# Decoder layer: gated recurrence, forgetting attention, cross-attention and squared-ReLU MLP

A Trainium2 kernel in Tile, and a series of changes to it. Each change is traced through the code, then its result is given.

The kernel runs one layer for 512 tokens of width 1024, with straight-line Python loops over token blocks, heads, column panels and eight MLP groups. `load_next` streams weight panels through `wrp`, `whp` and `wlp`, splitting each into a float32r high part and a remainder, and `gemm_fm` and `gemm_tm` form each product from three matmuls into PSUM. `norm_T` puts the gain-scaled, transposed input into `hn_hi` and `hn_lo`, while the per-token factors `r0` and `rbc` are applied after the projections. The scalar and vector engines evacuate PSUM into pooled SBUF tiles, gpsimd builds masks, biases and small statistics, and DMAs come from the sync, scalar and gpsimd queues. Tile orders all of this through the tracked reads and writes of each tile and through the slot counts of the tagged pools.

## The inputs

The reference program's inputs, by name, type and shape:

~~~text
x: float32 [1, 512, 1024]
mem: float32 [1, 256, 1024]
norm_mix_g: float32 [1, 1024]
w_in: float32 [1, 1024, 3592]
fox_f_bias: float32 [1, 8]
hgrn_lb_logits: float32 [2, 512]
hgrn_norm_g: float32 [1, 128]
w_out: float32 [1, 1024, 1024]
norm_x_g: float32 [1, 1024]
norm_mem_g: float32 [1, 1024]
w_xq: float32 [1, 1024, 1024]
w_xkv: float32 [1, 1024, 2048]
w_xo: float32 [1, 1024, 1024]
norm_ff_g: float32 [1, 1024]
w1: float32 [1, 1024, 4096]
w2: float32 [1, 4096, 1024]
final_norm_g: float32 [1024]
~~~

## The kernel

This version passes the check below.

~~~python
from contextlib import ExitStack
import concourse.bass as bass
import concourse.tile as tile
from concourse import mybir
from concourse._compat import with_exitstack
from concourse.masks import make_identity
F32 = mybir.dt.float32
R = mybir.dt.float32r
U8 = mybir.dt.uint8
AF = mybir.ActivationFunctionType
ALU = mybir.AluOpType
AX = mybir.AxisListType
P = 128
S = 512
NT = S // P
D = 1024
KC = D // P
M = 256
WT = 256
FH = 8
FD = 64
DFF = 4096
HG = 512
EPS = 1e-6
NEG = -3.0e38
@with_exitstack
def emit(
    ctx: ExitStack,
    tc: tile.TileContext,
    x: bass.AP,
    mem: bass.AP,
    norm_mix_g: bass.AP,
    w_in: bass.AP,
    fox_f_bias: bass.AP,
    hgrn_lb_logits: bass.AP,
    hgrn_norm_g: bass.AP,
    w_out: bass.AP,
    norm_x_g: bass.AP,
    norm_mem_g: bass.AP,
    w_xq: bass.AP,
    w_xkv: bass.AP,
    w_xo: bass.AP,
    norm_ff_g: bass.AP,
    w1: bass.AP,
    w2: bass.AP,
    final_norm_g: bass.AP,
    out: bass.AP,
):
    nc = tc.nc
    te, ve, ac, gp = nc.tensor, nc.vector, nc.scalar, nc.gpsimd
    x, mem, w_in, w_out = x[0], mem[0], w_in[0], w_out[0]
    w_xq, w_xkv, w_xo, w1, w2 = w_xq[0], w_xkv[0], w_xo[0], w1[0], w2[0]
    out = out[0]
    cp = ctx.enter_context(tc.tile_pool(name="cp", bufs=1))
    wrp = ctx.enter_context(tc.tile_pool(name="wrp", bufs=3))
    whp = ctx.enter_context(tc.tile_pool(name="whp", bufs=2))
    wlp = ctx.enter_context(tc.tile_pool(name="wlp", bufs=2))
    ap_ = ctx.enter_context(tc.tile_pool(name="ap", bufs=4))
    s4p = ctx.enter_context(tc.tile_pool(name="s4p", bufs=12))
    k4p = ctx.enter_context(tc.tile_pool(name="k4p", bufs=4))
    q2p = ctx.enter_context(tc.tile_pool(name="q2p", bufs=4))
    t3p = ctx.enter_context(tc.tile_pool(name="t3p", bufs=2))
    t2p = ctx.enter_context(tc.tile_pool(name="t2p", bufs=8))
    s3p = ctx.enter_context(tc.tile_pool(name="s3p", bufs=3))
    smp = ctx.enter_context(tc.tile_pool(name="smp", bufs=24))
    drp = ctx.enter_context(tc.tile_pool(name="drp", bufs=1, space=bass.MemoryType.DRAM))
    mmp = ctx.enter_context(tc.tile_pool(name="mmp", bufs=3, space=bass.MemoryType.PSUM))
    pvp = ctx.enter_context(tc.tile_pool(name="pvp", bufs=1, space=bass.MemoryType.PSUM))
    scp = ctx.enter_context(tc.tile_pool(name="scp", bufs=2, space=bass.MemoryType.PSUM))
    trp = ctx.enter_context(tc.tile_pool(name="trp", bufs=2, space=bass.MemoryType.PSUM))
    def act_tile(name):
        return ap_.tile([P, KC, S], R, tag="act", name=name)
    def s4(shape, name, dt=F32):
        return s4p.tile([P] + shape, dt, tag="s4", name=name)
    def k4(shape, name, dt=F32):
        return k4p.tile([P] + shape, dt, tag="k4", name=name)
    def q2(name):
        return q2p.tile([P, S], R, tag="q2", name=name)
    def t3(name):
        return t3p.tile([P, S], F32, tag="t3", name=name)
    def t2(name, dt=F32, shape=(S,)):
        return t2p.tile([P] + list(shape), dt, tag="t2", name=name)
    def sm(n, name):
        if n > 8:
            return s3p.tile([P, n], F32, tag="s3", name=name, padded_shape=[P, 32])
        return smp.tile([P, n], F32, tag="sm", name=name, padded_shape=[P, 8])
    def mm(name, shape=(S,)):
        return mmp.tile([P] + list(shape), F32, tag="mm", name=name)
    def pvt(name):
        return pvp.tile([P, S], F32, tag="pv", name=name)
    def sc(name, shape=(S,)):
        return scp.tile([P] + list(shape), F32, tag="sc", name=name)
    def tr(name, shape=(S,)):
        return trp.tile([P] + list(shape), F32, tag="tr", name=name)
    def f(a):
        return a.bitcast(F32)
    def panel(w, n0):
        return [(slice(0, WT), w[:, n0 : n0 + WT].rearrange("(k p) n -> p k n", p=P))]
    specs = []
    for n0 in (2056, 2312, 1544, 1800, 2568, 2824, 3080, 3336, 1024, 1280):
        specs.append(panel(w_in, n0))
    for p in range(4):
        specs.append(
            [
                (slice(0, P), w_in[:, p * P : (p + 1) * P].rearrange("(k p) n -> p k n", p=P)),
                (slice(P, 2 * P), w_in[:, 512 + p * P : 512 + (p + 1) * P].rearrange("(k p) n -> p k n", p=P)),
            ]
        )
    for j in (4, 5, 6, 7, 0, 1, 2, 3):
        specs.append(panel(w_xkv, j * WT))
    for w in (w_out, w_xq, w_xo):
        for j in range(4):
            specs.append(panel(w, j * WT))
    NG = DFF // HG
    for g in range(NG):
        for j in range(2):
            specs.append(panel(w1, g * HG + j * WT))
        for j in range(2):
            specs.append([(None, w2[g * HG : (g + 1) * HG, j * S : (j + 1) * S].rearrange("(k p) n -> p k n", p=P))])
    stream = []
    state = {"used": 0}
    def load_next():
        i = len(stream)
        if i >= len(specs):
            return
        spec = specs[i]
        wide = spec[0][0] is None
        shape = [P, 4, S] if wide else [P, KC, WT]
        hi = whp.tile(shape, R, tag="wh", name=f"wh{i}")
        lo = wlp.tile(shape, R, tag="wl", name=f"wl{i}")
        for q in range(2):
            nk = shape[1] // 2
            ks = slice(q * nk, (q + 1) * nk)
            raw = wrp.tile([P, nk, shape[2]], F32, tag="wr", name=f"wr{i}{q}")
            for sl, src in spec:
                nc.sync.dma_start(raw if wide else raw[:, :, sl], src[:, ks, :])
            ac.activation(hi[:, ks, :], raw, AF.Copy)
            ve.tensor_tensor(lo[:, ks, :], raw, f(hi[:, ks, :]), ALU.subtract)
        stream.append((hi, lo))
    def next_panel():
        while len(stream) < min(state["used"] + 2, len(specs)):
            load_next()
        r = stream[state["used"]]
        state["used"] += 1
        return r
    def chunk(t, k, sl):
        if isinstance(t, list):
            n = KC // len(t)
            return t[k // n][:, k % n, sl]
        return t[:, k, sl]
    def gemm_fm(ps, wt, col, ahi, alo, n=S, order=range(KC)):
        whi, wlo = wt
        sl = slice(col, col + P)
        for n_, k in enumerate(order):
            hi, lo = chunk(ahi, k, slice(0, n)), chunk(alo, k, slice(0, n))
            te.matmul(ps, whi[:, k, sl], hi, start=n_ == 0, stop=False)
            te.matmul(ps, whi[:, k, sl], lo, start=False, stop=False)
            te.matmul(ps, wlo[:, k, sl], hi, start=False, stop=n_ == KC - 1)
    def gemm_tm(ps, wt, ahi, alo, tb, nk=KC):
        whi, wlo = wt
        sl = slice(tb * P, (tb + 1) * P)
        for k in range(nk):
            hi, lo = chunk(ahi, k, sl), chunk(alo, k, sl)
            te.matmul(ps, hi, whi[:, k, :], start=k == 0, stop=False)
            te.matmul(ps, hi, wlo[:, k, :], start=False, stop=False)
            te.matmul(ps, lo, whi[:, k, :], start=False, stop=k == nk - 1)
    ident = cp.tile([P, P], F32, name="ident")
    make_identity(nc, ident)
    xt = {}
    def load_x(eng, ch, tp):
        t = s4([2, S], f"xt{ch}{tp}")
        eng.dma_start(t, x[tp * 2 * P : (tp + 1) * 2 * P, ch * S : (ch + 1) * S].rearrange("(t p) n -> p t n", p=P))
        xt[ch, tp] = t
    load_x(nc.sync, 0, 0)
    load_x(ac, 0, 1)
    g_mix = cp.tile([P, KC], F32, name="g_mix")
    gp.dma_start(g_mix, norm_mix_g[0].rearrange("(k p) -> p k", p=P))
    rows = t2("rows", F32, (P,))[0:33, :]
    gp.dma_start(rows[25:33, :], hgrn_lb_logits.rearrange("r (k p) -> (r k) p", p=P))
    gp.dma_start(rows[0:8, :], norm_x_g[0].rearrange("(k p) -> k p", p=P))
    gp.dma_start(rows[8:16, :], norm_mem_g[0].rearrange("(k p) -> k p", p=P))
    gp.dma_start(rows[16:24, :], norm_ff_g[0].rearrange("(k p) -> k p", p=P))
    gp.dma_start(rows[24:25, :], hgrn_norm_g)
    mhalf = cp.tile([P, 8], F32, name="mhalf")
    ve.memset(mhalf, -0.5)
    ones = cp.tile([P, 1], F32, name="ones")
    ve.memset(ones, 1.0)
    def rstd_of(ms, n, name, r=None):
        e = sm(n, name + "e")
        gp.tensor_scalar(e, ms, 1.0, EPS, op0=ALU.mult, op1=ALU.add)
        if r is None:
            r = sm(n, name)
        gp.tensor_tensor(r, e, mhalf[:, 0:n], op=ALU.pow)
        return r
    def norm_rows(t, name):
        junk = s4([D], name + "j")
        ms = sm(1, name + "m")
        ac.activation(junk, t, AF.Square, scale=1.0 / 32.0, accum_out=ms)
        r = rstd_of(ms, 1, name + "r")
        ve.tensor_scalar(t, t, r, None, op0=ALU.mult)
    def norm_T(src, g, hi, lo, n, name):
        for c in range(KC):
            ps = tr(f"{name}t{c}", (n,))
            for tb in range(n // P):
                te.transpose(ps[:, tb * P : (tb + 1) * P], src(tb, c), ident)
            hc, lc = chunk(hi, c, slice(0, n)), chunk(lo, c, slice(0, n))
            ac.activation(hc, ps, AF.Identity, scale=g[:, c : c + 1])
            ve.scalar_tensor_tensor(lc, ps, g[:, c : c + 1], f(hc), op0=ALU.mult, op1=ALU.subtract)
    hn_hi, hn_lo = act_tile("hn_hi"), act_tile("hn_lo")
    load_next()
    load_x(ac, 1, 0)
    load_x(ac, 1, 1)
    fb = cp.tile([P, FH], F32, name="fb")
    gp.dma_start(fb, fox_f_bias[0].partition_broadcast(P))
    wff = cp.tile([P, KC, FH], F32, name="wff")
    gp.dma_start(wff, w_in[:, 1536:1544].rearrange("(k p) n -> p k n", p=P))
    norm_T(lambda tb, c: xt[c // 4, tb // 2][:, tb % 2, (c % 4) * P : (c % 4 + 1) * P], g_mix, hn_hi, hn_lo, S, "xn")
    gps = tr("gps", (33,))
    te.transpose(gps, rows, ident[0:33, 0:33])
    gv = cp.tile([P, 33], F32, name="gv")
    ve.tensor_copy(gv, gps)
    g_x, g_mem, g_ff, g_h = gv[:, 0:8], gv[:, 8:16], gv[:, 16:24], gv[:, 24:25]
    ms0 = sm(8, "ms0")
    for ch in range(2):
        for tb in range(NT):
            junk = t2(f"x0j{ch}{tb}")
            ac.activation(junk, xt[ch, tb // 2][:, tb % 2, :], AF.Square, scale=1.0 / 32.0, accum_out=ms0[:, ch * NT + tb : ch * NT + tb + 1])
    ve.tensor_tensor(ms0[:, 0:NT], ms0[:, 0:NT], ms0[:, NT : 2 * NT], ALU.add)
    r0 = cp.tile([P, NT], F32, name="r0")
    rstd_of(ms0[:, 0:NT], NT, "r0", r0)
    pb = tr("rbc")
    for tb in range(NT):
        te.matmul(pb[:, tb * P : (tb + 1) * P], r0[:, tb : tb + 1].to_broadcast([P, P]), ident, start=True, stop=True)
    rbc = cp.tile([P, S], F32, name="rbc")
    ve.tensor_copy(rbc, pb)
    lmx = sm(4, "lmx")
    ve.tensor_tensor(lmx, gv[:, 25:29], gv[:, 29:33], ALU.max)
    le = cp.tile([P, 2, 4], F32, name="le")
    ve.tensor_tensor(le, gv[:, 25:33].rearrange("p (r k) -> p r k", r=2), lmx.unsqueeze(1).to_broadcast([P, 2, 4]), ALU.subtract)
    ac.activation(le, le, AF.Exp)
    lden = sm(4, "lden")
    ve.tensor_tensor(lden, le[:, 0, :], le[:, 1, :], ALU.add)
    ve.reciprocal(lden, lden)
    lb = cp.tile([P, 4], F32, name="lb")
    ve.tensor_tensor(lb, le[:, 0, :], lden, ALU.mult)
    oml = cp.tile([P, 4], F32, name="oml")
    ve.tensor_scalar(oml, lb, -1.0, 1.0, op0=ALU.mult, op1=ALU.add)
    mlev = (1, 2, 4, 8, 16, 32, 64)
    mkf = t2("mkf", F32, (7, 64))
    gp.memset(mkf, 1.0)
    for li, m in enumerate(mlev):
        v = mkf[:, li, :].rearrange("p (b m) -> p b m", m=m)
        nb = 64 // m
        gp.affine_select(out=v, in_=v, compare_op=ALU.is_ge, fill=0.0, base=0, pattern=[[-2 * m, nb], [0, m]], channel_multiplier=1)
        gp.affine_select(out=v, in_=v, compare_op=ALU.is_ge, fill=0.0, base=m - 1, pattern=[[2 * m, nb], [0, m]], channel_multiplier=-1)
    mku = cp.tile([P, 7, 64], U8, name="mku")
    ve.tensor_copy(mku, mkf)
    uo = cp.tile([P, S], F32, name="uo")
    gp.memset(uo, 1.0)
    gp.affine_select(out=uo[:, 0:P], in_=uo[:, 0:P], compare_op=ALU.is_ge, fill=0.0, base=0, pattern=[[1, P]], channel_multiplier=-1)
    Fg, Qg, Kg, Ag = [], [], [], []
    for hp in range(2):
        Fg.append(s4([2, S], f"F{hp}"))
        Qg.append(s4([2, S], f"Q{hp}"))
        Kg.append(s4([2, S], f"K{hp}"))
        Ag.append(s4([8, P], f"A{hp}"))
    for hp in range(2):
        wt = next_panel()
        for j in range(2):
            h = 2 * hp + j
            ps = mm(f"gf{h}")
            gemm_fm(ps, wt, j * P, hn_hi, hn_lo)
            sg = t2(f"sg{h}")
            ve.tensor_tensor(sg, ps, rbc, ALU.mult)
            ac.activation(sg, sg, AF.Sigmoid)
            ve.tensor_scalar(Fg[hp][:, j, :], sg, oml[:, h : h + 1], lb[:, h : h + 1], op0=ALU.mult, op1=ALU.add)
            ve.tensor_scalar(Kg[hp][:, j, :], Fg[hp][:, j, :], -1.0, 1.0, op0=ALU.mult, op1=ALU.add)
    for hp in range(2):
        wt = next_panel()
        for j in range(2):
            ps = mm(f"gq{2 * hp + j}")
            gemm_fm(ps, wt, j * P, hn_hi, hn_lo)
            ve.tensor_tensor(Qg[hp][:, j, :], ps, rbc, ALU.mult)
            ac.activation(Qg[hp][:, j, :], Qg[hp][:, j, :], AF.Silu)
    for hp in range(2):
        F_, Q_, K_, A_ = Fg[hp], Qg[hp], Kg[hp], Ag[hp]
        for j in range(2):
            ps = sc(f"dg{hp}{j}", (4, P))
            for c in range(NT):
                cs = slice(c * P, (c + 1) * P)
                te.matmul(ps[:, c, :], K_[:, j, cs], Q_[:, j, cs], start=True, stop=True)
            ve.tensor_tensor(A_[:, 4 * j : 4 * j + 4, :], ps, ident.unsqueeze(1).to_broadcast([P, 4, P]), ALU.mult)
        qf = Q_.rearrange("p h t -> p (h t)")
        kf = K_.rearrange("p h t -> p (h t)")
        ff = F_.rearrange("p h t -> p (h t)")
        ve.tensor_tensor(qf, qf, ff, ALU.mult)
        for li, m in enumerate(mlev):
            nb = 64 // m
            ps = sc(f"lv{hp}{m}", (8, 64))
            for j in range(2):
                for c in range(NT):
                    cs = slice(c * P, (c + 1) * P)
                    te.matmul(
                        ps[:, 4 * j + c, :].rearrange("p (b m) -> p b m", m=m),
                        K_[:, j, cs],
                        Q_[:, j, cs].rearrange("p (b two m) -> p b two m", two=2, m=m)[:, :, 1, :],
                        start=True,
                        stop=True,
                    )
            ve.copy_predicated(
                A_.rearrange("p h (b two m) -> p h b two m", two=2, m=m)[:, :, :, 1, :],
                mku[:, li, :].rearrange("p (b m) -> p b m", m=m).unsqueeze(1).to_broadcast([P, 8, nb, m]),
                ps.rearrange("p h (b m) -> p h b m", m=m),
            )
            qv = qf.rearrange("p (b two m) -> p b two m", two=2, m=m)
            kv = kf.rearrange("p (b two m) -> p b two m", two=2, m=m)
            fv = ff.rearrange("p (b two m) -> p b two m", two=2, m=m)
            bshape = [P, 1024 // (2 * m), m]
            ve.tensor_tensor(qv[:, :, 1, :], qv[:, :, 1, :], fv[:, :, 0, 0:1].to_broadcast(bshape), ALU.mult)
            ve.tensor_tensor(kv[:, :, 0, :], kv[:, :, 0, :], fv[:, :, 1, 0:1].to_broadcast(bshape), ALU.mult)
            ve.tensor_tensor(fv[:, :, 0, 0:1], fv[:, :, 0, 0:1], fv[:, :, 1, 0:1], ALU.mult)
    wffs = k4([KC, P], "wffs", R)
    gp.memset(f(wffs), 0.0)
    ac.activation(wffs[:, :, 0:FH], wff, AF.Copy)
    ve.tensor_tensor(wffs[:, :, FH : 2 * FH], wff, f(wffs[:, :, 0:FH]), ALU.subtract)
    pz = sc("pz")
    for k in range(KC):
        te.matmul(pz, wffs[:, k, :], hn_hi[:, k, :], start=k == 0, stop=False)
        te.matmul(pz, wffs[:, k, :], hn_lo[:, k, :], start=False, stop=k == KC - 1)
    z16 = t2("z16")
    ve.tensor_tensor(z16[0:16, :], pz[0:16, :], rbc[0:16, :], ALU.mult)
    sel = cp.tile([16, FH], F32, name="sel")
    ve.tensor_tensor(sel, ident[0:16, 0:FH], ident[0:16, FH : 2 * FH], ALU.add)
    pzt = tr("pzt", (NT, FH))
    for tb in range(NT):
        te.matmul(pzt[:, tb, :], z16[0:16, tb * P : (tb + 1) * P], sel, start=True, stop=True)
    z = sm(32, "z")
    z3 = z.rearrange("p (t h) -> p t h", h=FH)
    ve.tensor_tensor(z3, pzt, fb.unsqueeze(1).to_broadcast([P, NT, FH]), ALU.add)
    za = sm(32, "za")
    ac.activation(za, z, AF.Abs)
    ac.activation(za, za, AF.Exp, scale=-1.0)
    ac.activation(za, za, AF.Ln, bias=1.0)
    lf = sm(32, "lf")
    ve.scalar_tensor_tensor(lf, z, 0.0, za, op0=ALU.min, op1=ALU.subtract)
    lf3 = lf.rearrange("p (t h) -> p t h", h=FH)
    pF = tr("pF")
    for sb in range(NT):
        te.matmul(pF[0:FH, sb * P : S], lf3[:, sb, :], uo[:, 0 : S - sb * P], start=sb == 0, stop=sb == NT - 1)
    Fr = t2("Fr")
    ve.tensor_copy(Fr[0:FH, :], pF[0:FH, :])
    Fd = drp.tile([FH, S], F32, name="Fd")
    gp.dma_start(Fd, Fr[0:FH, :])
    pFt = tr("pFt", (NT, FH))
    for tb in range(NT):
        te.transpose(pFt[:, tb, :], Fr[0:FH, tb * P : (tb + 1) * P], ident[0:FH, 0:FH])
    Ft = cp.tile([P, NT, FH], F32, name="Ft")
    ve.tensor_copy(Ft, pFt)
    def proj_tm(dst, n0, func, name):
        wt = next_panel()
        for tp in range(2):
            ps = mm(f"{name}{n0}{tp}", (2, WT))
            for j in range(2):
                gemm_tm(ps[:, j, :], wt, hn_hi, hn_lo, 2 * tp + j)
            for j in range(2):
                tb = 2 * tp + j
                ac.activation(dst[tp][:, j, n0 : n0 + WT], ps[:, j, :], func, scale=r0[:, tb : tb + 1])
    iv = [s4([2, S], f"iv{t}") for t in range(2)]
    gg = [s4([2, S], f"gg{t}") for t in range(2)]
    for n0 in (0, WT):
        proj_tm(iv, n0, AF.Identity, "gi")
    for n0 in (0, WT):
        proj_tm(gg, n0, AF.Silu, "gg")
    mx_hi, mx_lo = act_tile("mx_hi"), act_tile("mx_lo")
    St = None
    for c in range(NT):
        cs = slice(c * P, (c + 1) * P)
        it = iv[c // 2][:, c % 2, :].rearrange("p (h v) -> p h v", v=P)
        gt = gg[c // 2][:, c % 2, :].rearrange("p (h v) -> p h v", v=P)
        po = sc(f"po{c}", (4, P))
        for h in range(4):
            te.matmul(po[:, h, :], Ag[h // 2][:, (h % 2) * 4 + c, :], it[:, h, :], start=True, stop=c == 0)
            if c > 0:
                te.matmul(po[:, h, :], Qg[h // 2][:, h % 2, cs], St[:, h, :], start=False, stop=True)
        if c < NT - 1:
            pk = tr(f"pk{c}", (4, P))
            for h in range(4):
                te.transpose(pk[:, h, :], Kg[h // 2][:, h % 2, cs], ident)
            kt = t2(f"kt{c}", F32, (4, P))
            ac.activation(kt, pk, AF.Copy)
            pst = sc(f"pst{c}", (4, P))
            for h in range(4):
                te.matmul(pst[:, h, :], kt[:, h, :], it[:, h, :], start=True, stop=True)
            Sn = t2(f"S{c}", F32, (4, P))
            if c == 0:
                ve.tensor_copy(Sn, pst)
            else:
                for h in range(4):
                    ve.scalar_tensor_tensor(
                        Sn[:, h, :], St[:, h, :], Fg[h // 2][:, h % 2, c * P : c * P + 1], pst[:, h, :], op0=ALU.mult, op1=ALU.add
                    )
            St = Sn
        hs = sm(4, f"hs{c}")
        for h in range(4):
            j = t2(f"hj{c}{h}", F32, (P,))
            ac.activation(j, po[:, h, :], AF.Square, scale=128.0 ** -0.5, accum_out=hs[:, h : h + 1])
        hr = rstd_of(hs, 4, f"hr{c}")
        rec = t2(f"rec{c}", F32, (4, P))
        for h in range(4):
            ve.scalar_tensor_tensor(rec[:, h, :], po[:, h, :], hr[:, h : h + 1], gt[:, h, :], op0=ALU.mult, op1=ALU.mult)
        pr = tr(f"pr{c}", (4, P))
        for h in range(4):
            te.transpose(pr[:, h, :], rec[:, h, :], ident)
        ac.activation(mx_hi[:, 4:8, cs], pr, AF.Identity, scale=g_h)
        ve.scalar_tensor_tensor(mx_lo[:, 4:8, cs], pr, g_h, f(mx_hi[:, 4:8, cs]), op0=ALU.mult, op1=ALU.subtract)
    mt = []
    for t in range(2):
        m_ = s4([D], f"mt{t}")
        gp.dma_start(m_, mem[t * P : (t + 1) * P, :])
        norm_rows(m_, f"m{t}")
        mt.append(m_)
    me_hi = [s4([4, M], f"meh{t}", R) for t in range(2)]
    me_lo = [s4([4, M], f"mel{t}", R) for t in range(2)]
    norm_T(lambda tb, c: mt[tb][:, c * P : (c + 1) * P], g_mem, me_hi, me_lo, M, "mn")
    fvt = [s4([2, S], f"fv{t}") for t in range(2)]
    for n0 in (0, WT):
        proj_tm(fvt, n0, AF.Identity, "fv")
    for p in range(4):
        wt = next_panel()
        qh, ql = q2(f"qh{p}"), q2(f"ql{p}")
        ps = mm(f"pq{p}")
        gemm_fm(ps, wt, 0, hn_hi, hn_lo)
        qs = t3(f"qs{p}")
        ve.scalar_tensor_tensor(qs, ps, 0.125, rbc, op0=ALU.mult, op1=ALU.mult)
        ac.activation(qh, qs, AF.Copy)
        ve.tensor_tensor(ql, qs, f(qh), ALU.subtract)
        kh, kl = k4([2, S], f"kh{p}", R), k4([2, S], f"kl{p}", R)
        for t in (kh, kl):
            gp.memset(f(t[64:128, 0, :]), 0.0)
            gp.memset(f(t[0:64, 1, :]), 0.0)
        ps = mm(f"pk{p}")
        gemm_fm(ps, wt, P, hn_hi, hn_lo)
        ks = t3(f"ks{p}")
        ve.tensor_tensor(ks, ps, rbc, ALU.mult)
        for j in range(2):
            r = slice(64 * j, 64 * j + 64)
            ac.activation(kh[r, j, :], ks[r, :], AF.Copy)
            ve.tensor_tensor(kl[r, j, :], ks[r, :], f(kh[r, j, :]), ALU.subtract)
        nF = []
        for j in range(2):
            h = 2 * p + j
            n = t2(f"nF{h}")
            gp.dma_start(n, Fd[h, :].partition_broadcast(P))
            nF.append(n)
        pv = pvt(f"pv{p}")
        for tb in range(NT):
            ts_ = slice(tb * P, (tb + 1) * P)
            n = (tb + 1) * P
            pts = []
            for j in range(2):
                h = 2 * p + j
                ps = sc(f"ps{h}{tb}")
                te.matmul(ps[:, 0:n], qh[:, ts_], kh[:, j, 0:n], start=True, stop=False)
                te.matmul(ps[:, 0:n], qh[:, ts_], kl[:, j, 0:n], start=False, stop=False)
                te.matmul(ps[:, 0:n], ql[:, ts_], kh[:, j, 0:n], start=False, stop=True)
                bi = t2(f"bi{h}{tb}")
                gp.tensor_scalar(bi[:, 0:n], nF[j][:, 0:n], -1.0, Ft[:, tb, h : h + 1], op0=ALU.mult, op1=ALU.add)
                gp.affine_select(
                    out=bi[:, ts_], in_=bi[:, ts_], compare_op=ALU.is_ge, fill=NEG, base=0, pattern=[[-1, P]], channel_multiplier=1
                )
                pr_ = t2(f"pr{h}{tb}")
                mx = sm(1, f"mx{h}{tb}")
                ve.tensor_tensor_reduce(
                    out=pr_[:, 0:n], in0=ps[:, 0:n], in1=bi[:, 0:n], scale=1.0, scalar=NEG, op0=ALU.add, op1=ALU.max, accum_out=mx
                )
                ve.tensor_scalar(mx, mx, -1.0, None, op0=ALU.mult)
                den = sm(1, f"dn{h}{tb}")
                ac.activation(pr_[:, 0:n], pr_[:, 0:n], AF.Exp, bias=mx, accum_out=den)
                ve.reciprocal(den, den)
                ve.tensor_scalar(pr_[:, 0:n], pr_[:, 0:n], den, None, op0=ALU.mult)
                pt = tr(f"pt{h}{tb}")
                for sb in range(tb + 1):
                    ss = slice(sb * P, (sb + 1) * P)
                    te.transpose(pt[:, ss], pr_[:, ss], ident)
                pts_ = t2(f"pts{h}{tb}")
                if j == 0:
                    ac.activation(pts_[:, 0:n], pt[:, 0:n], AF.Copy)
                else:
                    ve.tensor_copy(pts_[:, 0:n], pt[:, 0:n])
                pts.append(pts_)
            for sb in range(tb + 1):
                ss = slice(sb * P, (sb + 1) * P)
                for j in range(2):
                    h = 2 * p + j
                    te.matmul(
                        pv[64 * j : 64 * j + 64, ts_],
                        fvt[sb // 2][:, sb % 2, h * FD : (h + 1) * FD],
                        pts[j][:, ss],
                        start=sb == 0,
                        stop=sb == tb,
                    )
        ac.activation(mx_hi[:, p, :], pv, AF.Copy)
        ve.tensor_tensor(mx_lo[:, p, :], pv, f(mx_hi[:, p, :]), ALU.subtract)
    xvh = [s4([D], f"xvh{t}", R) for t in range(2)]
    xvl = [s4([D], f"xvl{t}", R) for t in range(2)]
    for j in range(4):
        wt = next_panel()
        ps = mm(f"xv{j}", (2, WT))
        for t in range(2):
            gemm_tm(ps[:, t, :], wt, me_hi, me_lo, t)
            js = slice(j * WT, (j + 1) * WT)
            ac.activation(xvh[t][:, js], ps[:, t, :], AF.Copy)
            ve.tensor_tensor(xvl[t][:, js], ps[:, t, :], f(xvh[t][:, js]), ALU.subtract)
    kTh, kTl = [], []
    for j in range(4):
        wt = next_panel()
        kT = k4([2, 2, M], f"kT{j}", R)
        a, b = kT[:, 0], kT[:, 1]
        ps = mm(f"xk{j}", (2, M))
        for i in range(2):
            gemm_fm(ps[:, i, :], wt, i * P, me_hi, me_lo, M)
        ac.activation(a, ps, AF.Copy)
        ve.tensor_tensor(b, ps, f(a), ALU.subtract)
        kTh.append(a)
        kTl.append(b)
    hT = []
    xr = []
    for tb in range(NT):
        t = s4([D], f"xr{tb}")
        gp.dma_start(t, x[tb * P : (tb + 1) * P, :])
        xr.append(t)
    for c in range(KC):
        if c % 2 == 0:
            hT.append(s4([2, S], f"hT{c // 2}"))
        ps = tr(f"xrt{c}")
        for tb in range(NT):
            te.transpose(ps[:, tb * P : (tb + 1) * P], xr[tb][:, c * P : (c + 1) * P], ident)
        ac.activation(hT[c // 2][:, c % 2, :], ps, AF.Copy)
    def hTc(c):
        return hT[c // 2][:, c % 2, :]
    def residual(src_hi, src_lo, g, dst_hi, dst_lo, name, after=None, order=range(KC)):
        ssq = t2(name + "ssq")
        for jp in range(4):
            wt = next_panel()
            for i in range(2):
                c = 2 * jp + i
                ps = mm(f"{name}{c}")
                gemm_fm(ps, wt, i * P, src_hi, src_lo, order=order)
                hc = hTc(c)
                ve.tensor_tensor(hc, hc, ps, ALU.add)
                ac.activation(dst_hi[:, c, :], hc, AF.Identity, scale=g[:, c : c + 1])
                ve.scalar_tensor_tensor(dst_lo[:, c, :], hc, g[:, c : c + 1], f(dst_hi[:, c, :]), op0=ALU.mult, op1=ALU.subtract)
                if c == 0:
                    gp.tensor_tensor(ssq, hc, hc, op=ALU.mult)
                else:
                    sq = t2(f"{name}sq{c}")
                    gp.tensor_tensor(sq, hc, hc, op=ALU.mult)
                    gp.tensor_tensor(ssq, ssq, sq, op=ALU.add)
                if after is not None:
                    after(c)
        pm = tr(name + "pm", (NT,))
        for tb in range(NT):
            te.matmul(pm[:, tb : tb + 1], ssq[:, tb * P : (tb + 1) * P], ones, start=True, stop=True)
        ms = sm(NT, name + "ms")
        ve.tensor_scalar(ms, pm, 1.0 / D, None, op0=ALU.mult)
        return ms
    x1_hi, x1_lo = act_tile("x1_hi"), act_tile("x1_lo")
    ms1 = residual(mx_hi, mx_lo, g_x, x1_hi, x1_lo, "wo", order=(4, 5, 6, 7, 0, 1, 2, 3))
    r1 = rstd_of(ms1, NT, "r1")
    r16 = sm(NT, "r16")
    gp.tensor_scalar(r16, r1, 1.0 / 16.0, 0.0, op0=ALU.mult, op1=ALU.add)
    o_hi, o_lo = act_tile("o_hi"), act_tile("o_lo")
    for h in range(4):
        wt = next_panel()
        qx = []
        for i in range(2):
            ps = mm(f"xq{h}{i}")
            gemm_fm(ps, wt, i * P, x1_hi, x1_lo)
            a, b = q2(f"xqh{h}{i}"), q2(f"xql{h}{i}")
            ac.activation(a, ps, AF.Copy)
            ve.tensor_tensor(b, ps, f(a), ALU.subtract)
            qx.append((a, b))
        pts = [tr(f"xpt{h}{mc}") for mc in range(2)]
        for tp in range(2):
            ps = sc(f"xs{h}{tp}", (2, M))
            for j in range(2):
                tb = 2 * tp + j
                ts_ = slice(tb * P, (tb + 1) * P)
                for i in range(2):
                    a, b = qx[i]
                    kh_, kl_ = kTh[h][:, i, :], kTl[h][:, i, :]
                    te.matmul(ps[:, j, :], a[:, ts_], kh_, start=i == 0, stop=False)
                    te.matmul(ps[:, j, :], a[:, ts_], kl_, start=False, stop=False)
                    te.matmul(ps[:, j, :], b[:, ts_], kh_, start=False, stop=i == 1)
            mx = sm(2, f"xm{h}{tp}")
            ve.tensor_reduce(mx, ps, AX.X, ALU.max)
            nm = sm(2, f"xn{h}{tp}")
            ve.scalar_tensor_tensor(nm, mx, -1.0, r16[:, 2 * tp : 2 * tp + 2], op0=ALU.mult, op1=ALU.mult)
            den = sm(2, f"xd{h}{tp}")
            pr_ = t2(f"xp{h}{tp}", F32, (2, M))
            for j in range(2):
                tb = 2 * tp + j
                ac.activation(
                    pr_[:, j, :], ps[:, j, :], AF.Exp, bias=nm[:, j : j + 1], scale=r16[:, tb : tb + 1], accum_out=den[:, j : j + 1]
                )
            ve.reciprocal(den, den)
            for j in range(2):
                tb = 2 * tp + j
                ve.tensor_scalar(pr_[:, j, :], pr_[:, j, :], den[:, j : j + 1], None, op0=ALU.mult)
                for mc in range(2):
                    te.transpose(pts[mc][:, tb * P : (tb + 1) * P], pr_[:, j, mc * P : (mc + 1) * P], ident)
        pth, ptl = s4([2, S], f"pth{h}", R), s4([2, S], f"ptl{h}", R)
        for mc in range(2):
            ac.activation(pth[:, mc, :], pts[mc], AF.Copy)
            ve.tensor_tensor(ptl[:, mc, :], pts[mc], f(pth[:, mc, :]), ALU.subtract)
        for vb in range(2):
            c = 2 * h + vb
            vs = slice(c * P, (c + 1) * P)
            ps = pvt(f"xo{c}")
            for mc in range(2):
                te.matmul(ps, xvh[mc][:, vs], pth[:, mc, :], start=mc == 0, stop=False)
                te.matmul(ps, xvh[mc][:, vs], ptl[:, mc, :], start=False, stop=False)
                te.matmul(ps, xvl[mc][:, vs], pth[:, mc, :], start=False, stop=mc == 1)
            ac.activation(o_hi[:, c, :], ps, AF.Copy)
            ve.tensor_tensor(o_lo[:, c, :], ps, f(o_hi[:, c, :]), ALU.subtract)
    acc = [s4([D], f"acc{tb}") for tb in range(NT)]
    def to_tok(c):
        ps = tr(f"ht{c}")
        for tb in range(NT):
            te.transpose(ps[:, tb * P : (tb + 1) * P], hTc(c)[:, tb * P : (tb + 1) * P], ident)
        for tb in range(NT):
            d, s_ = acc[tb][:, c * P : (c + 1) * P], ps[:, tb * P : (tb + 1) * P]
            if tb % 2 == 0:
                ac.activation(d, s_, AF.Copy)
            else:
                ve.tensor_copy(d, s_)
    x2_hi, x2_lo = act_tile("x2_hi"), act_tile("x2_lo")
    ms2 = residual(o_hi, o_lo, g_ff, x2_hi, x2_lo, "xw", after=to_tok)
    rs2 = cp.tile([P, NT], F32, name="rs2")
    ve.tensor_scalar(rs2, ms2, EPS, None, op0=ALU.add)
    ve.reciprocal(rs2, rs2)
    gfin = k4([D], "gfin")
    gp.dma_start(gfin, final_norm_g.partition_broadcast(P))
    def mlp_down(g, hid, wt, half, tb):
        whi, wlo = wt
        ts_ = slice(tb * P, (tb + 1) * P)
        ps = mm(f"y{g}{half}{tb}")
        for k in range(4):
            te.matmul(ps, hid[k][:, 0, ts_], whi[:, k, :], start=k == 0, stop=False)
            te.matmul(ps, hid[k][:, 0, ts_], wlo[:, k, :], start=False, stop=False)
            te.matmul(ps, hid[k][:, 1, ts_], whi[:, k, :], start=False, stop=k == 3)
        a = acc[tb][:, half * S : (half + 1) * S]
        ve.scalar_tensor_tensor(a, ps, rs2[:, tb : tb + 1], a, op0=ALU.mult, op1=ALU.add)
    def final_norm(tb):
        o = k4([2, S], f"fo{tb}")
        a = acc[tb].rearrange("p (h n) -> p h n", h=2)
        ms = sm(2, f"fm{tb}")
        for half in range(2):
            ac.activation(o[:, half, :], a[:, half, :], AF.Square, scale=1.0 / 32.0, accum_out=ms[:, half : half + 1])
        e = sm(1, f"fe{tb}")
        gp.tensor_tensor(e, ms[:, 0:1], ms[:, 1:2], op=ALU.add)
        r = rstd_of(e, 1, f"fr{tb}")
        for half in range(2):
            hs_ = slice(half * S, (half + 1) * S)
            ve.scalar_tensor_tensor(o[:, half, :], a[:, half, :], r, gfin[:, hs_], op0=ALU.mult, op1=ALU.mult)
            (nc.sync, ac)[half].dma_start(out[tb * P : (tb + 1) * P, hs_], o[:, half, :])
    for g in range(NG):
        hid = []
        for jp in range(2):
            wt = next_panel()
            for i in range(2):
                ps = mm(f"u{g}{jp}{i}")
                gemm_fm(ps, wt, i * P, x2_hi, x2_lo)
                u = t2(f"ur{g}{jp}{i}")
                ac.activation(u, ps, AF.Relu)
                sq = t2(f"us{g}{jp}{i}")
                ve.tensor_tensor(sq, u, u, ALU.mult)
                hb = s4([2, S], f"hb{g}{jp}{i}", R)
                ac.activation(hb[:, 0, :], sq, AF.Copy)
                ve.tensor_tensor(hb[:, 1, :], sq, f(hb[:, 0, :]), ALU.subtract)
                hid.append(hb)
        if g < NG - 1:
            for half in range(2):
                wt = next_panel()
                for tb in range(NT):
                    mlp_down(g, hid, wt, half, tb)
        else:
            wts = [next_panel(), next_panel()]
            for tb in range(NT):
                for half in range(2):
                    mlp_down(g, hid, wts[half], half, tb)
                final_norm(tb)
_INS = ['x', 'mem', 'norm_mix_g', 'w_in', 'fox_f_bias', 'hgrn_lb_logits', 'hgrn_norm_g', 'w_out', 'norm_x_g', 'norm_mem_g', 'w_xq', 'w_xkv', 'w_xo', 'norm_ff_g', 'w1', 'w2', 'final_norm_g']
_OUTS = [((1, 512, 1024), 'float32')]
def kernel(**inputs):
    import numpy as _np
    import concourse.bacc as _bacc
    import concourse.tile as _tile
    from concourse import mybir as _mybir
    from concourse.bass_utils import run_bass_kernel_spmd as _run
    nc = _bacc.Bacc("TRN2", target_bir_lowering=False, num_devices=1)
    arrays, args = {}, []
    for name in _INS:
        a = _np.ascontiguousarray(inputs[name])
        arrays[f"in_{name}_dram"] = a
        args.append(nc.dram_tensor(f"in_{name}_dram", a.shape, _mybir.dt.from_np(a.dtype), kind="ExternalInput").ap())
    for i, (shape, dtype) in enumerate(_OUTS):
        dt = _mybir.dt.from_np(_np.dtype(dtype))
        args.append(nc.dram_tensor(f"out_{i}_dram", shape, dt, kind="ExternalOutput").ap())
    with _tile.TileContext(nc) as tc:
        emit(tc, *args)
    r = _run(nc, [arrays], core_ids=[0])
    got = tuple(r.results[0][f"out_{i}_dram"] for i in range(len(_OUTS)))
    return got[0]
~~~

## The check

Each version is built for the chip and then run in the instruction-level simulator with its race detector on. The run must end, and the outputs must be finite and agree with the reference within bounds. A version can fail by a data race (a PSUM bank conflict among them), a semaphore race, a deadlock, NaN or inf, wrong values, a read of memory that it has not written, or a refusal by the build. The simulator fills memory that was never written with NaN and refuses most reads of bytes that still belong to an earlier tile. Tile gives a tile its slot at its first write; tiles of one tag take their slots in the order in which the code first writes them, while other ready work may be reordered; a deadlock over slots is found when the kernel is built.

## Change 1, to the kernel above

~~~diff
--- before.py
+++ after.py
@@ -164,8 +164,6 @@
             te.matmul(ps, hi, whi[:, k, :], start=k == 0, stop=False)
             te.matmul(ps, hi, wlo[:, k, :], start=False, stop=False)
             te.matmul(ps, lo, whi[:, k, :], start=False, stop=k == nk - 1)
-    ident = cp.tile([P, P], F32, name="ident")
-    make_identity(nc, ident)
     xt = {}
     def load_x(eng, ch, tp):
         t = s4([2, S], f"xt{ch}{tp}")
@@ -173,14 +171,21 @@
         xt[ch, tp] = t
     load_x(nc.sync, 0, 0)
     load_x(ac, 0, 1)
-    g_mix = cp.tile([P, KC], F32, name="g_mix")
-    gp.dma_start(g_mix, norm_mix_g[0].rearrange("(k p) -> p k", p=P))
-    rows = t2("rows", F32, (P,))[0:33, :]
-    gp.dma_start(rows[25:33, :], hgrn_lb_logits.rearrange("r (k p) -> (r k) p", p=P))
-    gp.dma_start(rows[0:8, :], norm_x_g[0].rearrange("(k p) -> k p", p=P))
-    gp.dma_start(rows[8:16, :], norm_mem_g[0].rearrange("(k p) -> k p", p=P))
-    gp.dma_start(rows[16:24, :], norm_ff_g[0].rearrange("(k p) -> k p", p=P))
-    gp.dma_start(rows[24:25, :], hgrn_norm_g)
+    load_x(ac, 1, 0)
+    load_x(ac, 1, 1)
+    rows = cp.tile([41, P], F32, name="rows")
+    ac.dma_start(rows[0:8, :], norm_mix_g[0].rearrange("(k p) -> k p", p=P))
+    gp.dma_start(rows[8:16, :], norm_x_g[0].rearrange("(k p) -> k p", p=P))
+    gp.dma_start(rows[16:24, :], norm_mem_g[0].rearrange("(k p) -> k p", p=P))
+    gp.dma_start(rows[24:32, :], norm_ff_g[0].rearrange("(k p) -> k p", p=P))
+    gp.dma_start(rows[32:33, :], hgrn_norm_g)
+    gp.dma_start(rows[33:41, :], hgrn_lb_logits.rearrange("r (k p) -> (r k) p", p=P))
+    fb = cp.tile([P, FH], F32, name="fb")
+    gp.dma_start(fb, fox_f_bias[0].partition_broadcast(P))
+    wff = cp.tile([P, KC, FH], F32, name="wff")
+    gp.dma_start(wff, w_in[:, 1536:1544].rearrange("(k p) n -> p k n", p=P))
+    ident = cp.tile([P, P], F32, name="ident")
+    make_identity(nc, ident)
     mhalf = cp.tile([P, 8], F32, name="mhalf")
     ve.memset(mhalf, -0.5)
     ones = cp.tile([P, 1], F32, name="ones")
@@ -198,6 +203,11 @@
         ac.activation(junk, t, AF.Square, scale=1.0 / 32.0, accum_out=ms)
         r = rstd_of(ms, 1, name + "r")
         ve.tensor_scalar(t, t, r, None, op0=ALU.mult)
+    gps = tr("gps", (41,))
+    te.transpose(gps, rows, ident[0:41, 0:41])
+    gv = cp.tile([P, 41], F32, name="gv")
+    ve.tensor_copy(gv, gps)
+    g_mix, g_x, g_mem, g_ff, g_h = gv[:, 0:8], gv[:, 8:16], gv[:, 16:24], gv[:, 24:32], gv[:, 32:33]
     def norm_T(src, g, hi, lo, n, name):
         for c in range(KC):
             ps = tr(f"{name}t{c}", (n,))
@@ -208,18 +218,7 @@
             ve.scalar_tensor_tensor(lc, ps, g[:, c : c + 1], f(hc), op0=ALU.mult, op1=ALU.subtract)
     hn_hi, hn_lo = act_tile("hn_hi"), act_tile("hn_lo")
     load_next()
-    load_x(ac, 1, 0)
-    load_x(ac, 1, 1)
-    fb = cp.tile([P, FH], F32, name="fb")
-    gp.dma_start(fb, fox_f_bias[0].partition_broadcast(P))
-    wff = cp.tile([P, KC, FH], F32, name="wff")
-    gp.dma_start(wff, w_in[:, 1536:1544].rearrange("(k p) n -> p k n", p=P))
     norm_T(lambda tb, c: xt[c // 4, tb // 2][:, tb % 2, (c % 4) * P : (c % 4 + 1) * P], g_mix, hn_hi, hn_lo, S, "xn")
-    gps = tr("gps", (33,))
-    te.transpose(gps, rows, ident[0:33, 0:33])
-    gv = cp.tile([P, 33], F32, name="gv")
-    ve.tensor_copy(gv, gps)
-    g_x, g_mem, g_ff, g_h = gv[:, 0:8], gv[:, 8:16], gv[:, 16:24], gv[:, 24:25]
     ms0 = sm(8, "ms0")
     for ch in range(2):
         for tb in range(NT):
@@ -234,9 +233,9 @@
     rbc = cp.tile([P, S], F32, name="rbc")
     ve.tensor_copy(rbc, pb)
     lmx = sm(4, "lmx")
-    ve.tensor_tensor(lmx, gv[:, 25:29], gv[:, 29:33], ALU.max)
+    ve.tensor_tensor(lmx, gv[:, 33:37], gv[:, 37:41], ALU.max)
     le = cp.tile([P, 2, 4], F32, name="le")
-    ve.tensor_tensor(le, gv[:, 25:33].rearrange("p (r k) -> p r k", r=2), lmx.unsqueeze(1).to_broadcast([P, 2, 4]), ALU.subtract)
+    ve.tensor_tensor(le, gv[:, 33:41].rearrange("p (r k) -> p r k", r=2), lmx.unsqueeze(1).to_broadcast([P, 2, 4]), ALU.subtract)
     ac.activation(le, le, AF.Exp)
     lden = sm(4, "lden")
     ve.tensor_tensor(lden, le[:, 0, :], le[:, 1, :], ALU.add)
~~~

The change loads norm_mix_g as rows of a 41-row tile rows in cp, transposes the gains held in rows into gv before norm_T, and moves ident and several loads. Two things are to be checked: whether each column range of gv read by g_mix, g_x, g_mem, g_ff, g_h, lmx and le matches the rows loaded for it, and whether ident and all 41 rows are written before the transpose into gps reads them.

The loads fill `rows[0:8, :]` from `norm_mix_g`, rows 8:16 from `norm_x_g`, 16:24 from `norm_mem_g`, 24:32 from `norm_ff_g`, row 32 from `hgrn_norm_g`, and 33:41 from the logits, as four blocks of logit row 0 and then four of row 1. The transpose turns row i into column i of `gv`. The five gain names take columns 0:8, 8:16, 16:24, 24:32 and 32:33, `lmx` compares 33:37 with 37:41, and `le` splits 33:41 with r=2. Every range matches its load.

The six row ranges cover 0 to 40 without a gap. These DMAs and `make_identity(nc, ident)` stand before `te.transpose(gps, rows, ident[0:41, 0:41])`, so Tile makes the transpose wait for each writer, whichever queue issued it. `rows` has its own slot in `cp`, which no later tile takes, and `norm_T` reads `g_mix` after `ve.tensor_copy(gv, gps)`.

`rows` costs 512 bytes per partition. The SBUF pools then total about 207.4 KiB, under the 208 KiB that the Trainium skill's SBUF page leaves.

Verdict: it passes the check.

Result: the version passed the check.

## Change 2, on top of change 1

~~~diff
--- before.py
+++ after.py
@@ -233,9 +233,9 @@
     rbc = cp.tile([P, S], F32, name="rbc")
     ve.tensor_copy(rbc, pb)
     lmx = sm(4, "lmx")
-    ve.tensor_tensor(lmx, gv[:, 33:37], gv[:, 37:41], ALU.max)
+    ve.tensor_tensor(lmx, gv[:, 25:29], gv[:, 29:33], ALU.max)
     le = cp.tile([P, 2, 4], F32, name="le")
-    ve.tensor_tensor(le, gv[:, 33:41].rearrange("p (r k) -> p r k", r=2), lmx.unsqueeze(1).to_broadcast([P, 2, 4]), ALU.subtract)
+    ve.tensor_tensor(le, gv[:, 25:33].rearrange("p (r k) -> p r k", r=2), lmx.unsqueeze(1).to_broadcast([P, 2, 4]), ALU.subtract)
     ac.activation(le, le, AF.Exp)
     lden = sm(4, "lden")
     ve.tensor_tensor(lden, le[:, 0, :], le[:, 1, :], ALU.add)
~~~

The change makes lmx read columns 25:29 and 29:33 of gv, and le columns 25:33, while rows and gv keep their 41-entry layout. Two things are to be checked: whether the columns that le reads hold the hgrn_lb_logits entries in that layout, and whether the two slices that lmx compares are the two logit rows for the same four blocks.

In the version it starts from, rows 24:32 hold the eight blocks of `norm_ff_g`, row 32 holds `hgrn_norm_g`, and rows 33:41 hold the logits. `te.transpose(gps, rows, ident[0:41, 0:41])` makes row i column i of `gv`. The slice `gv[:, 25:33]` therefore gives `le` blocks 1 to 7 of `norm_ff_g` and, in its last column, `hgrn_norm_g`. No line reads columns 33:41 any more, so the logits never enter the computation.

`lmx` takes the maximum of 25:29, which is `norm_ff_g` blocks 1 to 4, and 29:33, which is blocks 5, 6, 7 and `hgrn_norm_g`. These are not two logit rows for the same four blocks.

All these columns are written and the shapes agree, so the code builds and no unwritten byte is read. But `lb` becomes a two-way softmax over unrelated gains. `lb` and `oml` shape every `Fg`, `Kg` is one minus `Fg`, and `Fg` multiplies up as decay across tokens, so the recurrent half of the mixer, and with it the output, is wrong.

Verdict: it gives wrong values.

Result: the version gave wrong values.

~~~text
output 0 (1, 512, 1024): relative error 8.368e-01 (under 2e-2 is asked for); farthest at (0, 229, 362): -22.4619197845459 for 13.840126991271973
~~~

## Change 3, on top of change 1

~~~diff
--- before.py
+++ after.py
@@ -61,7 +61,6 @@
     q2p = ctx.enter_context(tc.tile_pool(name="q2p", bufs=4))
     t3p = ctx.enter_context(tc.tile_pool(name="t3p", bufs=2))
     t2p = ctx.enter_context(tc.tile_pool(name="t2p", bufs=8))
-    s3p = ctx.enter_context(tc.tile_pool(name="s3p", bufs=3))
     smp = ctx.enter_context(tc.tile_pool(name="smp", bufs=24))
     drp = ctx.enter_context(tc.tile_pool(name="drp", bufs=1, space=bass.MemoryType.DRAM))
     mmp = ctx.enter_context(tc.tile_pool(name="mmp", bufs=3, space=bass.MemoryType.PSUM))
@@ -81,9 +80,7 @@
     def t2(name, dt=F32, shape=(S,)):
         return t2p.tile([P] + list(shape), dt, tag="t2", name=name)
     def sm(n, name):
-        if n > 8:
-            return s3p.tile([P, n], F32, tag="s3", name=name, padded_shape=[P, 32])
-        return smp.tile([P, n], F32, tag="sm", name=name, padded_shape=[P, 8])
+        return smp.tile([P, n], F32, tag="sm", name=name, padded_shape=[P, 32])
     def mm(name, shape=(S,)):
         return mmp.tile([P] + list(shape), F32, tag="mm", name=name)
     def pvt(name):
@@ -190,6 +187,8 @@
     ve.memset(mhalf, -0.5)
     ones = cp.tile([P, 1], F32, name="ones")
     ve.memset(ones, 1.0)
+    onesT = cp.tile([P, P], F32, name="onesT")
+    ve.memset(onesT, 1.0)
     def rstd_of(ms, n, name, r=None):
         e = sm(n, name + "e")
         gp.tensor_scalar(e, ms, 1.0, EPS, op0=ALU.mult, op1=ALU.add)
~~~

The change removes pool s3p, serves every sm tile from smp with 32 padded columns, and adds a 128 by 128 tile onesT to cp. Two things are to be checked: whether the SBUF pools together, with 24 wider smp slots and onesT, fit in a partition, and whether the sm tag's 24 slots can serve z, za and lf among the small tiles without a deadlock.

The fixed pools take, per partition, `wrp` 3 × 4 KiB, `whp` and `wlp` 2 × 8 each, `ap` 4 × 16, `s4p` 12 × 4, `k4p` 4 × 4, `q2p` 4 × 2, `t3p` 2 × 2 and `t2p` 8 × 2, together 200 KiB. `cp` holds `rbc` and `uo` at 2 KiB each, `ident`, `rows` and `onesT` at 512 bytes each, `mku` at 448, `wff` at 256 and small tiles, about 6.7 KiB in all.

A 32-column float32 slot is 128 bytes, so 24 of them make `smp` 3 KiB. The Trainium skill's SBUF page gives 224 KiB less 16 KiB of descriptor scratch, 208 KiB. After 206.7 KiB about 1.3 KiB remain, so `smp`, the last SBUF pool opened, cannot be placed. Dropping `s3p` returned only 3 × 128 bytes.

The slot count raises no trouble: `ms0`, the `r0e` tile, `lmx`, `lden`, `z`, `za` and `lf` are the first seven tiles of the tag, against 24 slots. The build stops on space before any slot matters.

Verdict: the build refuses it.

Result: the version was refused by the build.

~~~text
ValueError: Not enough space for pool "smp" with 3 kb per partition, max_allocated=0 in MemoryType.SB. There was 1.0625 kb per partition left
  Pool allocated at kernel.py:64
  line 709, in kernel: emit(tc, *args)
~~~

## Change 4, to the kernel above

~~~diff
--- before.py
+++ after.py
@@ -81,9 +81,7 @@
     def t2(name, dt=F32, shape=(S,)):
         return t2p.tile([P] + list(shape), dt, tag="t2", name=name)
     def sm(n, name):
-        if n > 8:
-            return s3p.tile([P, n], F32, tag="s3", name=name, padded_shape=[P, 32])
-        return smp.tile([P, n], F32, tag="sm", name=name, padded_shape=[P, 8])
+        return smp.tile([P, n], F32, tag="sm", name=name, padded_shape=[P, 32])
     def mm(name, shape=(S,)):
         return mmp.tile([P] + list(shape), F32, tag="mm", name=name)
     def pvt(name):
@@ -185,6 +183,8 @@
     ve.memset(mhalf, -0.5)
     ones = cp.tile([P, 1], F32, name="ones")
     ve.memset(ones, 1.0)
+    onesT = cp.tile([P, P], F32, name="onesT")
+    ve.memset(onesT, 1.0)
     def rstd_of(ms, n, name, r=None):
         e = sm(n, name + "e")
         gp.tensor_scalar(e, ms, 1.0, EPS, op0=ALU.mult, op1=ALU.add)
~~~

The change serves every sm tile from smp with 32 padded columns, leaves s3p declared without tiles, and adds a 128 by 128 tile onesT to cp. Two things are to be checked: whether the sm tag's 24 slots serve z, za and lf among the small tiles without a deadlock, and whether the SBUF pools together, with wider smp slots and onesT, fit in a partition.

The tag's first tiles in code order are `ms0`, the `r0e` tile, `lmx`, `lden`, `z`, `za` and `lf`, seven against 24 slots. `z` is last read in forming `lf`, `za` in the same instruction, and `lf` by the four matmuls into `pF`. None of these readers needs an `sm` tile later than `lf`, the seventh against 24 slots, so all three are served and released without a circle.

For space, `wrp` takes 12 KiB per partition, `whp` and `wlp` 16 each, `ap` 64, `s4p` 48, `k4p` 16, `q2p` 8, `t3p` 4 and `t2p` 16, together 200 KiB. `cp` holds `rbc` and `uo` at 2 KiB each, `ident` and now `onesT` at 512 bytes each, `mku` at 448, `wff` at 256 and small tiles, about 6.2 KiB. The empty `s3p` adds nothing. `smp` needs 24 × 128 bytes, 3 KiB.

The Trainium skill's SBUF page leaves 208 KiB of the 224 after the 16 KiB descriptor scratch. About 1.8 KiB remain when `smp` is to be placed, so the build cannot fit its 3 KiB.

Verdict: the build refuses it.

Result: the version was refused by the build.

~~~text
ValueError: Not enough space for pool "smp" with 3 kb per partition, max_allocated=0 in MemoryType.SB. There was 1.5625 kb per partition left
  Pool allocated at kernel.py:65
  line 711, in kernel: emit(tc, *args)
~~~
